# A change to a kernel

A Trainium2 kernel in raw Bass. Each change is traced through the code before it is run; then its result is given, and at the end why.

## The inputs

From the reference program:

~~~python
D_MODEL = 1024
BATCH = 1
SEQ = 256
DEPTH = 2
N_MIXERS = 2
N_CONV_LAYERS = (DEPTH + 1) // 2
N_ATTN_LAYERS = DEPTH // 2
D_FF = 2816
CONV_WIDTH = 31
DIFF_HEAD_DIM = 64
N_DIFF_HEADS = D_MODEL // (2 * DIFF_HEAD_DIM)
Q_BLOCK = 128
EPS = 1e-6
kernel_name = "hybrid_conformer_conv_diff_attn_macaron"
_drawn_inputs = setup_inputs
def setup_inputs(seed: int = 0) -> dict:
    key = jax.random.key(seed)
    ks = jax.random.split(key, 24)
    D, F, W, H, d = D_MODEL, D_FF, CONV_WIDTH, N_DIFF_HEADS, DIFF_HEAD_DIM
    NC, NA = N_CONV_LAYERS, N_ATTN_LAYERS
    nrm = lambda k, shape, s: jax.random.normal(k, shape, jnp.float32) * s
    gain = lambda k, shape: 1.0 + nrm(k, shape, 0.02)
    return {
        "x": nrm(ks[0], (BATCH, SEQ, D), 1.0),
        "ffn_norm": gain(ks[1], (DEPTH, 2, D)),
        "ffn_w_in": nrm(ks[2], (DEPTH, 2, D, 2 * F), D ** -0.5),
        "ffn_w_out": nrm(ks[3], (DEPTH, 2, F, D), F ** -0.5),
        "mix_norm": gain(ks[4], (DEPTH, D)),
        "conv_w_in": nrm(ks[5], (NC, D, 2 * D), D ** -0.5),
        "conv_b_in": nrm(ks[6], (NC, 2 * D), 0.02),
        "conv_dw": nrm(ks[7], (NC, W, D), W ** -0.5),
        "conv_dw_b": nrm(ks[8], (NC, D), 0.02),
        "conv_ln_g": gain(ks[9], (NC, D)),
        "conv_ln_b": nrm(ks[10], (NC, D), 0.02),
        "conv_w_out": nrm(ks[11], (NC, D, D), D ** -0.5),
        "conv_b_out": nrm(ks[12], (NC, D), 0.02),
        "attn_w_qkv": nrm(ks[13], (NA, D, 3 * D), D ** -0.5),
        "attn_q_norm": gain(ks[14], (NA, d)),
        "attn_k_norm": gain(ks[15], (NA, d)),
        "attn_lq1": nrm(ks[16], (NA, d), 0.1),
        "attn_lk1": nrm(ks[17], (NA, d), 0.1),
        "attn_lq2": nrm(ks[18], (NA, d), 0.1),
        "attn_lk2": nrm(ks[19], (NA, d), 0.1),
        "attn_subln_g": gain(ks[20], (NA, 2 * d)),
        "attn_w_out": nrm(ks[21], (NA, D, D), D ** -0.5),
    }
def setup_inputs(seed=0):
    import zlib
    import numpy as np
    out = dict(_drawn_inputs(seed))
    spreads = {}
    factors = {'ffn_norm': 3.373,
     'mix_norm': 2.917,
     'conv_b_in': 3.73,
     'conv_ln_g': 3.484,
     'conv_ln_b': 3.742,
     'attn_q_norm': 7.459,
     'attn_k_norm': 7.827,
     'attn_subln_g': 6.488}
    for name, (base, spread) in spreads.items():
        noise = np.random.default_rng([zlib.crc32(name.encode()), seed]).standard_normal(out[name].shape)
        drawn = base * np.exp(spread * noise) if base else spread * noise
        out[name] = __import__('jax').numpy.asarray(drawn.astype(out[name].dtype))
    for name, factor in factors.items():
        out[name] = (out[name] * factor).astype(out[name].dtype)
    return out
~~~

## The kernel

This version passes the check below. Parts that the changes do not touch are left out, as marked.

~~~python
import math
from contextlib import ExitStack
import numpy as np
import concourse.bass as bass
from concourse import mybir
ALU = mybir.AluOpType
ACT = mybir.ActivationFunctionType
F32 = mybir.dt.float32
F32R = mybir.dt.float32r
AX_X = mybir.AxisListType.X
P = 128
D = 1024
T = 256
TT = T // P
KT = D // P
F = 2816
W = 31
PAD = W - 1
# ... lines 19 to 27 left out
BANK = 512
# ... lines 29 to 38 left out
ROWS = W + 3
# ... lines 40 to 46 left out
STAGES = [("ffn", 0, 0, FCH), ("conv", 0, 0, 2 * D // BANK), ("ffn", 0, 1, FCH),
# ... lines 48 to 73 left out
SC_SLOTS = 3
# ... lines 75 to 77 left out
TAPS_DONE = [VK * W - EARLY - 2, VK * W - EARLY - 1, VK * W]
def trunk(nc, x, ffn_norm, mix_norm, conv_b_in, conv_b_out,
          attn_q_norm, attn_k_norm, attn_lq1, attn_lk1, attn_lq2, attn_lk2, attn_subln_g,
          shape_first, shape_dist, conv_table, conv_diags, units, out):
    with ExitStack() as ctx:
        def sb(name, shape, dt=F32):
            return ctx.enter_context(nc.sbuf_tensor(name, shape, dt))
        def sem(name):
            return ctx.enter_context(nc.semaphore(name))
# ... lines 87 to 90 left out
        xg = sb("xg", [P, TT, D])
        gain = sb("gain", [P, 2, D])
        a_hi = sb("a_hi", [P, KT, T], F32R)
        a_lo = sb("a_lo", [P, KT, T], F32R)
        h_hi = sb("h_hi", [P, 2, 2, T], F32R)
        h_lo = sb("h_lo", [P, 2, 2, T], F32R)
        hs = sb("hs", [P, 2, TT, CH])
        hid, sil = hs[:, 0, :, :], hs[:, 1, :, :]
        first = sb("first", [P, P + KT])
        ident = first[:, 0:P]
        gain0 = first[:, P:P + KT]
# ... lines 102 to 109 left out
        acc = ctx.enter_context(nc.psum_tensor("acc", [P, 4, BANK], F32))
        pg = ctx.enter_context(nc.psum_tensor("pg", [P, 2, BANK], F32))
        pt = ctx.enter_context(nc.psum_tensor("pt", [P, 2, BANK], F32))
# ... lines 113 to 116 left out
        up = mix[:, at:at + VK * (PAD + T)].rearrange("p (k n) -> p k n", k=VK)
        at += VK * (PAD + T)
        up2 = mix[:, at:at + GROUPS * (LAG + P)].rearrange("p (g n) -> p g n", g=GROUPS)
        at += GROUPS * (LAG + P)
        cv = mix[:, at:at + KT * T].rearrange("p (k n) -> p k n", k=KT)
        at += KT * T
        cv2 = cv[:, VK:KT, :].rearrange("p k (h n) -> p (k h) n", h=2)
        table = mix[:, at:at + KT * ROWS + GROUPS]
        chan = mix[:, at:at + KT * ROWS].rearrange("p (k w) -> p k w", k=KT)
# ... lines 126 to 134 left out
        ln_v, ln_r, ln_b = mix[:, at:at + 2], mix[:, at + 2:at + 4], mix[:, at + 4:at + 6]
# ... lines 136 to 139 left out
        b_in = xg
        hT = cv[:, 0:2, :]
        at = 0
        qT = mix[:, at:at + H * T].rearrange("p (h n) -> p h n", h=H)
        at += H * T
        kT = mix[:, at:at + H * T].rearrange("p (h n) -> p h n", h=H)
        at += H * T
# ... lines 147 to 149 left out
        aT = spread[:, 0:AT_SLOTS * T].rearrange("p (s b n) -> p s b n", s=AT_SLOTS, b=TT)
        sc = spread[:, AT_SLOTS * T:(AT_SLOTS + 2 * SC_SLOTS) * T].rearrange("p (s c n) -> p s c n", s=SC_SLOTS, c=2)
        bias = hs[:, 1, :, :]
# ... lines 153 to 170 left out
        def score_banks(n):
            return acc if n < TURNOVER else pg
# ... lines 173 to 201 left out
        acc_done = sem("acc_done")
# ... lines 203 to 217 left out
        ln_b_set = sem("ln_b_set")
        ln_done = [sem(f"ln_done{j}") for j in range(KT // 2)]
        n_turned = sem("n_turned")
        act_done = sem("act_done")
        s_hi_done = sem("s_hi_done")
        s_lo_done = sem("s_lo_done")
# ... lines 224 to 231 left out
        q_placed = sem("q_placed")
        sc_done = sem("sc_done")
        mx_done = sem("mx_done")
        ex_done = sem("ex_done")
        pr_done = sem("pr_done")
        p_turned = sem("p_turned")
        p_placed = sem("p_placed")
        o_done = sem("o_done")
        osq_done = sem("osq_done")
        on_done = sem("on_done")
        on_turned = sem("on_turned")
        o_hi_done = sem("o_hi_done")
        o_lo_done = sem("o_lo_done")
        block = ctx.enter_context(nc.Block())
        def sums(g):
            return acc[:, 2 + g % 2, 0:P]
        def by_tensor(s, c):
            return c == FCH - 1 or s == 0 and c < FIRST_CHUNKS
        def out_factors(of, g, t):
            h0, count = OUT_GROUPS[g]
            return of[:, t, h0:h0 + count]
        def out_heads(of, g):
            h0, count = OUT_GROUPS[g]
            return of[:, h0 % GROUP * P:(h0 % GROUP + count) * P]
        def first_turn(block, k):
            if block == 0:
                return (pt[:, 0, 0:P], pt[:, 1, 0:P], acc[:, 1, 0:P], acc[:, 3, 0:P])[k]
            cols = slice(k % 2 * P, (k % 2 + 1) * P)
            return (pg[:, k // 2, cols], pt[:, k // 2, cols], acc[:, 1 + k // 2 * 2, cols])[block - 1]
# ... lines 261 to 269 stand in the diff
                if n >= RAW:
                    sp.wait_ge(lo_done, 2 * (n - RAW + 1))
                sp.dma_start(raw[n % RAW][:, :], units[n]).then_inc(raw_ready[n % RAW], 16)
            def load_quarter(n, k):
                cols = slice(k * BANK, (k + 1) * BANK)
                sp.dma_start(raw[n][:, cols], units[n][:, cols]).then_inc(quarter_ready[n][k], 16)
            def load_x(half, t):
                cols = slice(half * BANK, (half + 1) * BANK)
                sp.dma_start(xs[:, t, cols], x[0, t * P:(t + 1) * P, cols]).then_inc(x_loaded[half][t], 16)
            load_x(0, 0)
            load_quarter(0, 0)
            load_quarter(0, 1)
            load_x(0, 1)
            load_quarter(0, 2)
            load_quarter(0, 3)
            load_x(1, 0)
            load_x(1, 1)
            for k in range(4):
                load_quarter(1, k)
            for n in range(PIECED, UNITS):
                load(n)
            for half in range(2):
                for t in range(TT):
                    sp.wait_ge(x_ready, 4 * 5 + 2 * half + t + 1)
                    sp.dma_start(out[0, t * P:(t + 1) * P, half * BANK:(half + 1) * BANK],
                                 xs[:, t, half * BANK:(half + 1) * BANK]).then_inc(out_stored, 16)
            sp.wait_ge(out_stored, 16 * 4)
        @block.gpsimd
        def _(pool):
# ... lines 299 to 305 left out
            def set_bias(h):
                if h >= 2:
                    pool.wait_ge(mx_done, 2 * h - 2)
                nc.gpsimd.tensor_scalar(bias[:, h % 2, :], dist, -2.0 ** (-8.0 * (h + 1) / H), None, ALU.mult).then_inc(bias_set, 1)
# ... lines 310 to 313 left out
            for n, (kind, a, t) in enumerate(POWERS):
                src, dst = {"turn": lambda: (msq[:, a, :], rstd[:, a, :]), "ln": lambda: (ln_v, ln_r),
# ... lines 316 to 329 left out
                nc.gpsimd.tensor_tensor(dst, src, exponent[:, 0:src.shape[-1]], ALU.pow).then_inc(power_done, 1)
                if kind == "qk" and t == 1:
                    for h in ([2], [3], [4, 5, 6, 7], [])[a]:
                        set_bias(h)
                if kind == "turn" and a == 0:
                    pool.wait_ge(hi_done, 2 * 8)
                    load_gain(1)
                    pool.dma_start(dist[:, :], shape_dist).then_inc(dist_loaded, 16)
                    pool.dma_start(table, conv_table).then_inc(table_loaded, 16)
                    pool.dma_start(b_out, conv_b_out[0].partition_broadcast(P)).then_inc(b_out_loaded, 16)
                if kind == "turn" and a < 4:
                    if a:
                        pool.wait_ge(xg_ready, 4 * a)
                    load_gain(a + 2)
                if kind == "turn" and a == 0:
                    for h in range(DIAG_RING):
                        load_diags(h)
                if kind == "turn" and a == CONV:
                    for h in range(DIAG_RING, HALVES):
                        load_diags(h)
                if kind == "turn" and a == CONV + 1:
                    pool.wait_ge(x_ready, 4 * (CONV + 1))
                    with nc.allow_non_contiguous_dma(reason="per-feature vectors, once"):
                        for c in range(2):
                            for b, v in enumerate((attn_q_norm, attn_k_norm)):
                                pool.dma_start(gq[c * DH:(c + 1) * DH, b:b + 1],
                                               v[0].rearrange("(d a) -> d a", a=1)).then_inc(at_loaded, 16)
                        pool.dma_start(gs, attn_subln_g[0].rearrange("(d a) -> d a", a=1)).then_inc(at_loaded, 16)
                    for b, v in enumerate((attn_lq1, attn_lk1, attn_lq2, attn_lk2)):
                        pool.dma_start(lam4[:, b, :], v[0].partition_broadcast(P)).then_inc(at_loaded, 16)
        @block.tensor
# ... lines 361 to 373 stand in the diff
                        mm.then_inc(ends, 1)
            def first_unit(n, part, banks, hooks={}, i=0, norm=None):
                early = norm == 0
                if n >= 4:
                    unit_ready(n, i)
                hi, lo = w_hi[n % RING], w_lo[n % RING]
                pieces = [(k, t) for k in range(4) for t in range(TT)]
                if early:
                    pieces.sort(key=lambda piece: (piece[0] // 2, piece[1]))
                elif norm is not None:
                    pieces.sort(key=lambda piece: piece[1])
                for j, (k, t) in enumerate(pieces):
                    if j in hooks:
                        hooks[j]()
                    if early:
                        block = 2 * part + t
                        if k == 3:
                            pe.wait_ge(a_lo_done, block + 1)
                        else:
                            pe.wait_ge(tile_lo_done, 3 * block + k + 1)
                    elif norm is not None and k == 0:
                        pe.wait_ge(a_lo_done, 4 * norm + 2 * part + t + 1)
                    if early and k % 2 == 0:
                        pe.wait_ge(even_lo_done, 2 * n + k // 2 + 1)
                    elif n < 4:
                        pe.wait_ge(lo_done, 2 * n + k // 2 + 1)
                    kt = 4 * part + k
                    cols = slice(k * BANK, (k + 1) * BANK)
                    tok = slice(t * P, (t + 1) * P)
# ... lines 403 to 409 stand in the diff
                    s_hi, s_lo = left(k)
                    tok = slice(t * P, (t + 1) * P)
# ... lines 412 to 418 stand in the diff
                            if h == t == 1 and s + 1 < len(STAGES):
                                turn(s + 1, 0, 0)
                            for k in range(2):
                                part(k, t, (h,), k == 1, h == t == k == 0)
                else:
                    pieces = [(k, t) for k in range(2) for t in range(TT)]
                    if by_tile:
                        pieces.sort(key=lambda piece: piece[1])
                    for j, (k, t) in enumerate(pieces):
                        if j in hooks:
                            hooks[j]()
                        part(k, t, (0, 1), False, j == 0)
            def turn(r, half, t):
                if r:
                    pe.wait_ge(xg_ready, 4 * (r - 1) + 2 * half + t + 1)
                else:
                    pe.wait_ge(x_loaded[half][t], 16)
                if half:
                    pe.wait_ge(a_lo_done, 4 * r + t + 1)
                for k in range(4):
                    mm = pe.transpose(pt[:, t, k * P:(k + 1) * P] if r else first_turn(2 * half + t, k),
                                      (xg if r else xs)[:, t, half * BANK + k * P:half * BANK + (k + 1) * P], ident)
                mm.then_inc(turned, 1)
            def warm_up(count):
                for _ in range(count):
                    pe.matmul(pg[:, 0, :], h_hi[:, 0, 0, 0:P], h_hi[:, 0, :, :].rearrange("p k n -> p (k n)"),
                              start=True, stop=True)
            def enter(s, banks):
                if s == 0:
                    first_unit(0, 0, banks, {1: lambda: turn(0, 0, 1), 3: lambda: turn(0, 1, 0), 5: lambda: turn(0, 1, 1)}, norm=0)
                    first_unit(1, 1, banks, norm=0)
                    return
                turn(s, 0, 1)
                first_unit(UNIT0[s], 0, banks, {5: lambda: turn(s, 1, 0), 6: lambda: turn(s, 1, 1)}, norm=s)
                first_unit(UNIT0[s] + 1, 1, banks, norm=s)
            def ffn(s):
                f, u, o0 = FFN0[s], UNIT0[s], OUT0[s]
                banks = [pg[:, t, :] for t in range(TT)]
                banks0 = [acc[:, 2 * t, :] for t in range(TT)]
                def turn_gated(c):
                    pe.wait_ge(chunk_out, 2 * (o0 + c + 1))
                    for k in range(2):
                        for t in range(TT):
                            mm = pe.transpose(pt[:, 0, (2 * k + t) * P:(2 * k + t + 1) * P],
# ... lines 463 to 466 left out
                def left(slot):
                    return lambda k: (h_hi[:, slot, k, :], h_lo[:, slot, k, :])
                enter(s, banks0)
                def chunk(c, i, first):
# ... lines 471 to 474 left out
                    first_unit(n + 1, 1, banks, {3: lambda: turn_gated(0)} if first and by_tensor(s, 0) else {}, i)
                    hidden_ready(c - 1, i)
                    second_unit(s, n + 2, left((c - 1) % 2), first, False, {2: lambda: turn_gated(c)} if by_tensor(s, c) else {}, i)
# ... lines 478 to 485 left out
                second_unit(s, u + 32, left((FCH - 1) % 2), False, True)
            def a_left(w):
                return lambda k: (a_hi[:, 2 * w + k, :], a_lo[:, 2 * w + k, :])
            def conv(s):
                u, c0 = UNIT0[s], CHUNK0[s]
                chunks = STAGES[s][3]
                def turn_u(c):
# ... lines 493 to 495 left out
                    for k in range(2):
                        for t in range(TT):
                            mm = pe.transpose(pt[:, c % 2, (2 * k + t) * P:(2 * k + t + 1) * P],
                                              hid[:, t, k * P:(k + 1) * P], ident)
                    mm.then_inc(u_turned, 1)
                for c in range(chunks):
                    banks = [(acc if c % 2 else pg)[:, t, :] for t in range(TT)]
# ... lines 503 to 520 left out
                def turn_group(g):
# ... lines 522 to 524 left out
                    return pe.transpose(by_parity(k // 2)[:, :, at:at + PC], cv2[:, g, :], ident)
                def turn_tile(k):
                    pe.wait_ge(tap_done, TAPS_DONE[k])
                    for i in range(2):
                        mm = pe.transpose(by_parity(k // 2)[:, i, k % 2 * P:(k % 2 + 1) * P],
                                          cv[:, k, :].rearrange("p (m i) -> p i m", i=2)[:, i, :], ident)
# ... lines 531 to 534 left out
                turn_u(chunks - 1)
# ... lines 536 to 539 left out
                for g in (2, 3):
                    turn_group(g)
                taps(7)
                turn_group(4)
                turn_group(5).then_inc(c_turned, 1)
                taps(8)
                turn_group(6)
                turn_tile(0)
                turn_tile(1).then_inc(c_turned, 1)
                turn_group(0)
                turn_group(1)
                turn_tile(2).then_inc(c_turned, 1)
                taps(9)
                turn_group(7)
                turn_group(8)
                turn_group(9).then_inc(c_turned, 1)
                def norm_back(j):
                    pe.wait_ge(ln_done[j], 2)
                    for k in range(2):
                        for i in range(2):
                            mm = pe.transpose(norm_turn(2 * j + k)[:, i * P:(i + 1) * P],
                                              xg[:, i, (2 * j + k) * P:(2 * j + k + 1) * P], ident)
                    mm.then_inc(n_turned, 1)
                def keep_warm(count):
                    spare = w_hi[(u + 2 * chunks) % RING]
                    for _ in range(count):
                        pe.matmul(acc[:, 1, :], spare[:, 0:P], spare[:, 0:BANK], start=True, stop=True)
                unit_ready(u + 2 * chunks)
# ... lines 568 to 582 stand in the diff
                u = UNIT0[s]
                reads = ({}, {})
                def pt_free(bank):
                    for name, reader in (("q", q_placed), ("p", p_placed), ("v", o_placed), ("o", o_lo_done)):
                        if name in reads[bank]:
                            pe.wait_ge(reader, reads[bank][name])
                def turn_q(m, t):
                    pe.wait_ge(qn_done, TT * m + t + 1)
                    pt_free(t)
                    for k in range(GROUP):
                        mm = pe.transpose(pt[:, t, k * P:(k + 1) * P],
                                          xg[:, 0, t * BANK + k * P:t * BANK + (k + 1) * P], ident)
                    mm.then_inc(q_turned, 1)
                    reads[t]["q"] = TT * m + t + 1
                def scores(n):
                    h, t = divmod(n, TT)
                    keys = (t + 1) * P
                    if h % PAIR == 0 and t == 0:
                        pe.wait_ge(q_placed, 2 * (h // PAIR + 1))
                    if n == TURNOVER:
                        pe.wait_ge(qkv_out, 2 * (Q_AND_K[3] + 1))
                    if n >= 1:
                        pe.wait_ge(mx_done, n)
                    for c in range(2):
                        d = slice(c * DH, (c + 1) * DH)
                        mm = pe.matmul(score_banks(n)[:, c, 0:keys], qT[d, h, t * P:(t + 1) * P],
                                       kT[d, h, 0:keys], start=True, stop=True)
                    mm.then_inc(sc_done, 1)
                def turn_p(n):
                    pe.wait_ge(pr_done, n + 1)
                    pt_free(0)
                    for b in range(n % TT + 1):
                        mm = pe.transpose(pt[:, 0, b * P:(b + 1) * P], sc[:, n % SC_SLOTS, 0, b * P:(b + 1) * P], ident)
                    mm.then_inc(p_turned, 1)
                    reads[0]["p"] = n + 1
                def values(n):
# ... lines 619 to 622 left out
                    for b in range(t + 1):
                        mm = pe.matmul(pt[:, 1, 0:P], aT[:, n % AT_SLOTS, b, :], vv[:, b, h * P:(h + 1) * P],
# ... lines 625 to 627 left out
                def turn_o(g, t):
                    pe.wait_ge(on_done, TT * g + t + 1)
                    pt_free(t)
                    for k in range(OUT_GROUPS[g][1]):
                        mm = pe.transpose(pt[:, t, k * P:(k + 1) * P], out_heads(o_sb[:, t, :], g)[:, k * P:(k + 1) * P], ident)
                    mm.then_inc(on_turned, 1)
                    reads[t]["o"] = TT * g + t + 1
                hooks = {(3, 0): lambda: turn_q(0, 0), (3, 2): lambda: turn_q(0, 1), (3, 6): lambda: scores(0),
# ... lines 636 to 648 left out
                for c in range(6):
                    banks = [(acc[:, 2 + t, :] if c % 2 else pg[:, t, :]) for t in range(TT)]
# ... lines 651 to 655 left out
                    for part in range(2):
                        first_unit(u + 2 * c + part, part, banks,
                                   {at: do for (unit, at), do in hooks.items() if unit == 2 * c + part})
# ... lines 659 to 663 left out
                second_unit(s, u + 12, a_left(0), True, False,
                            {1: lambda: (values(8), scores(15)), 2: lambda: (values(9), turn_p(13)), 3: lambda: (values(10), turn_p(14))})
                second_unit(s, u + 13, a_left(1), False, False,
# ... lines 667 to 669 left out
                second_unit(s, u + 14, a_left(2), False, False,
                            {1: lambda: turn_o(1, 1), 2: lambda: (turn_o(2, 0), pe.wait_ge(o_lo_done, 4)), 3: lambda: turn_o(2, 1)}, by_tile=True)
                pe.wait_ge(o_lo_done, 6)
                second_unit(s, u + 15, a_left(3), False, True)
# ... lines 674 to 681 left out
        def _(act):
            def round_half(n, half, i=0):
# ... lines 684 to 688 left out
                nc.scalar.copy(w_hi[n % RING][:, cols], raw[n % RAW][:, cols]).then_inc(hi_done, 1)
            def tick(n, i=0, mid=None):
                if n + AHEAD < UNITS:
                    round_half(n + AHEAD, 0, i)
                if mid is not None:
# ... lines 694 to 696 left out
            def turn(r, half, t):
                act.wait_ge(turned, 4 * r + 2 * half + t + 1)
                nc.scalar.copy(a_hi[:, 4 * half:4 * half + 4, t * P:(t + 1) * P],
                               pt[:, t, :].rearrange("p (k n) -> p k n", k=4)).then_inc(a_hi_done, 1)
# ... lines 701 to 717 left out
            def ffn(s):
                f, u, c0 = FFN0[s], UNIT0[s], CHUNK0[s]
                def gate(c, i=0):
                    for t in range(TT):
                        act.wait_ge(chunk_done, 2 * (c0 + c) + t + 1 + i * 4)
                        src = pg[:, t, 0:CH] if c else acc[:, 2 * t, 0:CH]
                        nc.scalar.activation(sil[:, t, :], src, ACT.Silu,
                                             scale=rstd[:, s, t:t + 1]).then_inc(silu_done, 1)
                def hidden(c, i=0):
                    act.wait_ge(hid_turned, FCH * f + c + 1 + i * 2)
                    nc.scalar.copy(h_hi[:, c % 2, :, :].rearrange("p k n -> p (k n)"),
                                   pt[:, 0, :] if by_tensor(s, c) else hT.rearrange("p k n -> p (k n)")).then_inc(h_hi_done, 1)
                if s == 0:
                    def tile(half, t, k):
                        act.wait_ge(turned, 2 * half + t + 1)
                        kt = 4 * half + k
                        nc.scalar.activation(a_hi[:, kt, t * P:(t + 1) * P], first_turn(2 * half + t, k), ACT.Copy,
                                             scale=gain0[:, kt:kt + 1]).then_inc(a_hi_done if k == 3 else tile_hi_done, 1)
                    def quarter(n, k):
                        act.wait_ge(quarter_ready[n][k], 16)
                        cols = slice(k * BANK, (k + 1) * BANK)
                        nc.scalar.copy(w_hi[n][:, cols], raw[n][:, cols]).then_inc(hi_done if k % 2 else even_hi_done, 1)
                    act.wait_ge(warm_set, 1)
                    nc.scalar.activation(warm, h_hi[:, 0, 0, 0:1].bitcast(F32), ACT.Silu)
# ... lines 742 to 793 left out
            def conv(s):
                u, c0 = UNIT0[s], CHUNK0[s]
                chunks = STAGES[s][3]
                def place(c):
                    act.wait_ge(u_turned, c + 1)
                    for k in (2 * c, 2 * c + 1):
                        src = pt[:, c % 2, k % 2 * T:(k % 2 + 1) * T]
                        if k < VK:
                            mm = nc.scalar.copy(up[:, k, PAD:PAD + T], src)
                        else:
                            for half in range(2):
                                for i in range(2):
                                    mm = nc.scalar.copy(up2[i * PC:(i + 1) * PC, 2 * (k - VK) + half, LAG:LAG + P],
                                                        src[half * PC:(half + 1) * PC, :].rearrange("p (m i) -> p i m", i=2)[:, i, :])
                        mm.then_inc(u_placed, 1)
                def sigmoids(c):
                    for t in range(TT):
                        act.wait_ge(ab_done, 2 * c + t + 1)
                        nc.scalar.activation(sg[:, t, :], ab[:, t, CH:2 * CH], ACT.Sigmoid).then_inc(sig_done, 1)
                def take(g):
                    act.wait_ge(diag_used, 2 * (g + 1))
                    nc.scalar.activation(cv2[:, g, :], sums(g), ACT.Identity, bias=group_b[:, g:g + 1]).then_inc(cv_taken, 1)
                act.wait_ge(table_loaded, 16)
                enter(s)
                for c in range(chunks):
                    if c:
                        tick(u + 2 * c, 0, lambda: place(c - 1))
                    tick(u + 2 * c + 1)
                    if c < chunks - 1:
                        sigmoids(c)
                sigmoids(chunks - 1)
                take(0)
                take(1)
                place(chunks - 1)
                for g in range(2, GROUPS):
                    take(g)
                    if g in (4, 6):
                        round_half(u + 2 * chunks + AHEAD, (g - 4) // 2)
# ... lines 832 to 848 stand in the diff
                    tick(u + 2 * chunks + w)
            def attn(s):
                u, c0 = UNIT0[s], CHUNK0[s]
                def take(c, t):
                    act.wait_ge(chunk_done, 2 * (c0 + c) + t + 1)
                    src = acc[:, 2 + t, :] if c % 2 else pg[:, t, :]
                    if c in VALUES:
                        nc.scalar.activation(vv[:, t, VALUES.index(c) * BANK:(VALUES.index(c) + 1) * BANK], src, ACT.Copy,
                                             scale=rstd[:, s, t:t + 1]).then_inc(qkv_out, 1)
                        return
                    m = Q_AND_K.index(c)
                    if m:
                        act.wait_ge(q_turned, TT * (m - 1) + t + 1)
                    nc.scalar.activation(xg[:, 0, t * BANK:(t + 1) * BANK], src, ACT.Copy, scale=rstd[:, s, t:t + 1])
                    nc.scalar.activation(xg[:, 1, t * BANK:(t + 1) * BANK], src, ACT.Square,
                                         scale=rstd[:, s, t:t + 1]).then_inc(qkv_out, 1)
                def place_q(m, t):
                    if m == t == 0:
                        act.wait_ge(at_loaded, 16 * 9)
                    act.wait_ge(q_turned, TT * m + t + 1)
                    for a, dst in enumerate((qT, kT)):
                        mm = nc.scalar.activation(dst[:, PAIR * m:PAIR * (m + 1), t * P:(t + 1) * P],
                                                  pt[:, t, a * CH:(a + 1) * CH].rearrange("p (k n) -> p k n", k=PAIR), ACT.Copy,
                                                  scale=gq[:, a:a + 1])
                    mm.then_inc(q_placed, 1)
                def exps(n):
                    keys = (n % TT + 1) * P
                    act.wait_ge(mx_done, n + 1)
                    for c in range(2):
                        mm = nc.scalar.activation(sc[:, n % SC_SLOTS, c, 0:keys], sc[:, n % SC_SLOTS, c, 0:keys], ACT.Exp, scale=-1.0,
                                                  bias=mx[:, n % SC_SLOTS, c:c + 1], accum_out=sm[:, n % SC_SLOTS, c:c + 1])
                    mm.then_inc(ex_done, 1)
                def place_p(n):
# ... lines 882 to 885 left out
                    nc.scalar.copy(aT[:, n % AT_SLOTS, :, :].rearrange("p b n -> p (b n)")[:, 0:keys],
                                   pt[:, 0, 0:keys]).then_inc(p_placed, 1)
                def place_o(n):
# ... lines 889 to 891 left out
                    nc.scalar.activation(o_sb[:, t, k * P:(k + 1) * P], pt[:, 1, 0:P], ACT.Copy,
                                         scale=rs[:, n % 8, 0:1]).then_inc(o_placed, 1)
                def squares(g, t):
# ... lines 895 to 898 left out
                    nc.scalar.activation(out_heads(xg[:, 1, t * BANK:(t + 1) * BANK], g), out_heads(o_sb[:, t, :], g),
                                         ACT.Square).then_inc(osq_done, 1)
                def round_o(g, t):
                    h0, count = OUT_GROUPS[g]
                    act.wait_ge(on_turned, TT * g + t + 1)
                    nc.scalar.activation(a_hi[:, h0:h0 + count, t * P:(t + 1) * P],
                                         pt[:, t, 0:count * P].rearrange("p (k n) -> p k n", k=count), ACT.Copy,
                                         scale=gs).then_inc(o_hi_done, 1)
# ... lines 907 to 1018 left out
            act.dma_start(first[:, :], shape_first).then_inc(first_loaded, 16)
# ... lines 1020 to 1022 left out
        def _(dve):
# ... lines 1024 to 1035 left out
            def tick(n, i=0, mid=None):
                if n + AHEAD < UNITS:
                    rest_half(n + AHEAD, 0, i)
                if mid is not None:
# ... lines 1040 to 1042 left out
            def update(r, half, t, scale):
                cols = slice(half * BANK, (half + 1) * BANK)
                dve.wait_ge(acc_done, 4 * (r - 1) + 2 * half + t + 1)
                nc.vector.scalar_tensor_tensor(out=xs[:, t, cols], in0=acc[:, 2 * t + half, :], scalar=scale,
                                               in1=xs[:, t, cols], op0=ALU.mult, op1=ALU.add).then_inc(x_ready, 1)
            def times_gain(r, half, t):
# ... lines 1049 to 1051 left out
                nc.vector.tensor_tensor(xg[:, t, cols], xs[:, t, cols], gain[:, r % 2, cols], ALU.mult).then_inc(xg_ready, 1)
            def turn_rest(r, half, t):
                dve.wait_ge(a_hi_done, 4 * r + 2 * half + t + 1)
                dst = (slice(None), slice(4 * half, 4 * half + 4), slice(t * P, (t + 1) * P))
                nc.vector.tensor_tensor(a_lo[dst], pt[:, t, :].rearrange("p (k n) -> p k n", k=4),
                                        a_hi[dst].bitcast(F32), ALU.subtract).then_inc(a_lo_done, 1)
# ... lines 1058 to 1061 left out
            def enter(s, scale):
                if s == 0:
                    def tile(half, t, k):
                        block, kt = 2 * half + t, 4 * half + k
# ... lines 1066 to 1071 left out
                        nc.vector.scalar_tensor_tensor(out=a_lo[:, kt, tok], in0=first_turn(block, k),
                                                       scalar=gain0[:, kt:kt + 1], in1=a_hi[:, kt, tok].bitcast(F32),
# ... lines 1074 to 1111 left out
                for t in range(TT):
                    update(s, 0, t, scale)
                    times_gain(s, 0, t)
                for t in range(TT):
                    update(s, 1, t, scale)
# ... lines 1117 to 1126 left out
            def ffn(s):
                f, u, c0, o0 = FFN0[s], UNIT0[s], CHUNK0[s], OUT0[s]
                def gated(c, i=0):
                    for t in range(TT):
                        dve.wait_ge(silu_done, 2 * (FCH * f + c) + t + 1 + i * 4)
                        src = pg[:, t, CH:2 * CH] if c else acc[:, 2 * t, CH:2 * CH]
# ... lines 1133 to 1143 left out
                def hidden(c, i=0):
                    dve.wait_ge(h_hi_done, FCH * f + c + 1 + i * 2)
                    nc.vector.tensor_tensor(h_lo[:, c % 2, :, :].rearrange("p k n -> p (k n)"),
                                            pt[:, 0, :] if by_tensor(s, c) else hT.rearrange("p k n -> p (k n)"),
# ... lines 1148 to 1175 left out
            def conv(s):
                u, c0 = UNIT0[s], CHUNK0[s]
                chunks = STAGES[s][3]
                def glu(c):
                    src = acc if c % 2 else pg
# ... lines 1181 to 1191 left out
                def tap(k, j):
                    if j == 0:
                        dve.wait_ge(u_placed, k + 1)
                        mm = nc.vector.tensor_scalar(cv[:, k, :], up[:, k, 0:T], chan[:, k, 0:1], chan[:, k, W:W + 1],
                                                     ALU.mult, ALU.add)
                    else:
                        dve.wait_ge(tap_done, tapped[k])
                        mm = nc.vector.scalar_tensor_tensor(out=cv[:, k, :], in0=up[:, k, j:j + T], scalar=chan[:, k, j:j + 1],
                                                            in1=cv[:, k, :], op0=ALU.mult, op1=ALU.add)
# ... lines 1201 to 1223 left out
                    tap(1, j)
                    tap(2, j - EARLY)
                tick(u + 5)
                glu(3)
                for j in range(2 * EARLY, W):
                    tap(0, j)
                    tap(1, j)
                    tap(2, j - EARLY)
                for j in range(W - EARLY, W):
                    tap(2, j)
                assert tapped[:VK] == TAPS_DONE
                def stats(j):
                    for i in range(2):
                        mm = nc.vector.bn_stats(bn[:, i, j, :], by_parity(j)[:, i, :])
                    return mm
                for n, j in enumerate((2, 0, 1, 3)):
                    dve.wait_ge(c_turned, n + 1)
                    mm = stats(j)
                    if n == 0:
                        tick(u + 6)
                    if n == 2:
                        tick(u + 7)
                link(mm)
                for i in range(2):
                    mm = nc.vector.bn_aggr(mv[:, i, :], bn[:, i, :, :])
                link(mm)
                nc.vector.tensor_scalar(ln_v, mv[:, :, 1], EPS, None, ALU.add).then_inc(mean_done, 1)
                power_ready("ln", 0, 0)
# ... lines 1252 to 1265 stand in the diff
                norm(3)
                for kt in range(2, KT):
                    rest(kt)
                for w in range(3):
                    tick(u + 2 * chunks + w)
            def attn(s):
                u = UNIT0[s]
                def lambdas():
                    dve.wait_ge(at_loaded, 16 * 9)
                    link(nc.vector.tensor_scalar(gq[:, 0:1], gq[:, 0:1], DH ** -0.5, None, ALU.mult))
                    for a in range(2):
                        link(nc.vector.tensor_tensor(lprod, lam4[:, 2 * a, :], lam4[:, 2 * a + 1, :], ALU.mult))
                        mm = nc.vector.reduce_sum(lsum[:, a:a + 1], lprod, AX_X)
                        if a == 0:
                            link(mm)
                    mm.then_inc(lam_sum, 1)
                def groups(src, t, n):
                    return src[:, t, :].rearrange("p (g d) -> p g d", d=n)
                def halves(a):
                    return xg[:, a, :].rearrange("p (t n) -> p t n", t=TT)
                def norm(scaled, factors, n, done):
                    g = factors.shape[-1]
                    factors = factors.rearrange("p (g a) -> p g a", a=1).to_broadcast([P, g, n])
                    scaled = scaled.rearrange("p (g d) -> p g d", d=n)
                    nc.vector.tensor_tensor(scaled, scaled, factors, ALU.mult).then_inc(done, 1)
                def mean_squares(squared, g, n, under):
                    link(nc.vector.reduce_sum(g, squared.rearrange("p (g d) -> p g d", d=n), AX_X))
                    nc.vector.tensor_scalar(g, g, under / n, under * EPS, ALU.mult, ALU.add).then_inc(mean_done, 1)
# ... lines 1294 to 1296 left out
                def norm_qk(m, t):
                    power_ready("qk", m, t)
                    norm(halves(0)[:, t, :], grr[:, t, :], DH, qn_done)
# ... lines 1300 to 1302 left out
                def norm_out(g, t):
                    power_ready("out", g, t)
                    norm(out_heads(o_sb[:, t, :], g), out_factors(grro, g, t), P, on_done)
                def biased(n):
# ... lines 1307 to 1312 left out
                    for c in range(2):
                        mm = nc.vector.tensor_tensor_reduce(
                            sc[:, n % SC_SLOTS, c, 0:keys], score_banks(n)[:, c, 0:keys], bias[:, h % 2, 2 * P - keys:2 * P],
# ... lines 1316 to 1327 left out
                def rest_o(g, t):
                    h0, count = OUT_GROUPS[g]
                    dve.wait_ge(o_hi_done, TT * g + t + 1)
                    dst = (slice(None), slice(h0, h0 + count), slice(t * P, (t + 1) * P))
                    nc.vector.scalar_tensor_tensor(out=a_lo[dst], in0=pt[:, t, 0:count * P].rearrange("p (k n) -> p k n", k=count),
                                                   scalar=gs, in1=a_hi[dst].bitcast(F32), op0=ALU.mult,
# ... lines 1334 to 1436 left out
def weight_units(ffn_w_in, ffn_w_out, conv_w_in, conv_w_out, attn_w_qkv, attn_w_out):
# ... lines 1438 to 1445 left out
    for s, (kind, layer, which, chunks) in enumerate(STAGES):
        u = UNIT0[s]
        if kind == "ffn":
            first, second = halves(ffn_w_in[layer, which]), pairs(ffn_w_out[layer, which])
            out[u:u + 2] = first[0]
            out[u + 2:u + 32:3], out[u + 3:u + 32:3] = first[1:, 0], first[1:, 1]
            out[u + 4:u + 32:3], out[u + 32] = second[:-1], second[-1]
        else:
            first = halves(conv_w_in[0]) if kind == "conv" else banks(attn_w_qkv[0])
            out[u:u + 2 * chunks] = first.reshape(-1, P, UNIT)
            out[u + 2 * chunks:u + 2 * chunks + KT // 2] = pairs(conv_w_out[0] if kind == "conv" else attn_w_out[0])
    return out
def conv_layouts(dw, dw_b, ln_g, ln_b):
    per = np.concatenate([dw, dw_b[None], ln_g[None], ln_b[None]], axis=0)
    per = per.T.reshape(KT, P, ROWS).transpose(1, 0, 2).reshape(P, KT * ROWS)
    late = dw_b[VK * P:].reshape(GROUPS, PC).T
    table = np.concatenate([per, np.concatenate([late, late], axis=0)], axis=1)
    taps = dw[::-1, VK * P:].reshape(W, GROUPS, PC)
    spread = np.zeros((GROUPS, 2, PC, 2 * SHIFTS, PC), np.float32)
    c = np.arange(PC)
    for q in range(W):
# ... lines 1467 to 1470 left out
def kernel(**inputs):
# ... lines 1472 to 1480 left out
    gain0 = np.asarray(inputs["ffn_norm"])[0, 0].reshape(KT, P).T
    first = np.ascontiguousarray(np.concatenate([np.eye(P, dtype=np.float32), gain0], axis=1))
    for name, a in (("in_first", first), ("in_dist", np.where(away < 0, FAR, away).astype(np.float32))):
# ... lines 1484 to 1493 left out
    y = nc.dram_tensor("out_y", (1, T, D), F32, kind="ExternalOutput").ap()
    trunk(nc, *args, y)
    return run(nc, [arrays], core_ids=[0]).results[0]["out_y"]
~~~

## The check

Each version is built for the chip and then run in the instruction-level simulator with its race detector on. The run must end, and the outputs must be finite and agree with the reference within bounds. A version can fail by a data race, a semaphore race, a deadlock, NaN or inf, wrong values, a read of memory that it has not written, or a refusal by the build. The simulator fills memory that was never written with NaN and refuses most reads of bytes that still belong to an earlier tile. The race detector takes semaphore waits and drains, with what follows from them, as order. Queue order serves between TensorE's matmuls and transposes, except in the row-tile case below; on another engine it does not order a compute instruction's write after an earlier compute instruction's read, whatever the distance. It also counts as data races, when nothing orders them, two engines on one PSUM bank and 32-partition quadrant, reads included; two matmuls from different row tiles of one tiling mode into one bank and quadrant; and two Pool instructions in which different Q7 cores both read or both write the same 16 partitions, the cores being counted from each operand's start partition. A wait on an engine's compute instruction covers its earlier compute instructions. Most reads of SBUF or PSUM bytes last written under another tensor's name are refused, padding included.

## Change 1, to the kernel above

~~~diff
--- before.py
+++ after.py
@@ -261,9 +261,7 @@
         def by_parity(j):
             return (pg, pt)[j // 2][:, j % 2, :].rearrange("p (i n) -> p i n", i=2)
         def norm_turn(kt):
-            if kt < 2:
-                return acc[:, 2 * kt, 0:T]
-            return (pg[:, 1, :], pt[:, 0, :], pt[:, 1, :])[kt // 2 - 1][:, kt % 2 * T:(kt % 2 + 1) * T]
+            return (pg, pt)[kt // 4][:, kt // 2 % 2, kt % 2 * T:(kt % 2 + 1) * T]
         @block.sync
         def _(sp):
             def load(n):
@@ -361,13 +359,15 @@
         def _(pe):
             def unit_ready(n, i=0):
                 pe.wait_ge(lo_done, 2 * (n + 1) + i * 2 * RING)
-            def products(dst, stat_hi, stat_lo, moves, first, last, begins, ends=None):
+            def products(dst, stat_hi, stat_lo, moves, first, last, begins, ends=None, rests=None):
                 for j, (m_hi, _) in enumerate(moves):
                     mm = pe.matmul(dst[j], stat_hi, m_hi, start=first, stop=False)
                     if begins and j == 0:
                         mm.then_inc(unit_begun, 1)
                 for j, (_, m_lo) in enumerate(moves):
                     pe.matmul(dst[j], stat_hi, m_lo, start=False, stop=False)
+                if rests is not None:
+                    pe.wait_ge(s_lo_done, rests)
                 for j, (m_hi, _) in enumerate(moves):
                     mm = pe.matmul(dst[j], stat_lo, m_hi, start=False, stop=last)
                     if ends is not None:
@@ -403,7 +403,7 @@
                     end = kt == KT - 1
                     products([banks[t]], a_hi[:, kt, tok], a_lo[:, kt, tok], [(hi[:, cols], lo[:, cols])],
                              kt == 0, end, j == 0, chunk_done if end else None)
-            def second_unit(s, n, left, first, last, hooks={}, i=0, by_tile=False):
+            def second_unit(s, n, left, first, last, hooks={}, i=0, by_tile=False, rests=None):
                 unit_ready(n, i)
                 hi, lo = w_hi[n % RING], w_lo[n % RING]
                 def part(k, t, halves, end, begins):
@@ -412,7 +412,8 @@
                     moves = [(hi[:, k * D + h * BANK:k * D + (h + 1) * BANK],
                               lo[:, k * D + h * BANK:k * D + (h + 1) * BANK]) for h in halves]
                     products([acc[:, 2 * t + h, :] for h in halves], s_hi[:, tok], s_lo[:, tok], moves,
-                             first and k == 0, end, begins, acc_done if end else None)
+                             first and k == 0, end, begins, acc_done if end else None,
+                             rests + k if rests is not None and t == 0 else None)
                 if last:
                     for h in range(2):
                         for t in range(TT):
@@ -568,15 +569,14 @@
                 keep_warm(13)
                 norm_back(0)
                 norm_back(1)
-                keep_warm(3)
+                keep_warm(1)
                 for w in range(KT // 2 - 1):
-                    hooks = {0: lambda w=w: pe.wait_ge(s_lo_done, 2 * w + 1), 2: lambda w=w: pe.wait_ge(s_lo_done, 2 * w + 2)}
+                    hooks = {0: lambda w=w: pe.wait_ge(s_hi_done, 2 * w + 1), 2: lambda w=w: pe.wait_ge(s_hi_done, 2 * w + 2)}
                     if w == 0:
-                        hooks[1] = lambda: pe.wait_ge(act_done, 2)
                         hooks[3] = lambda: norm_back(2)
                     if w == 1:
                         hooks[1] = lambda: norm_back(3)
-                    second_unit(s, u + 2 * chunks + w, a_left(w), w == 0, False, hooks)
+                    second_unit(s, u + 2 * chunks + w, a_left(w), w == 0, False, hooks, rests=2 * w + 1)
                 pe.wait_ge(s_lo_done, KT)
                 second_unit(s, u + 2 * chunks + KT // 2 - 1, a_left(KT // 2 - 1), False, True)
             def attn(s):
@@ -832,17 +832,16 @@
                 nc.scalar.activation(warm, chan[:, 0, 0:1], ACT.Silu)
                 act.wait_ge(power_done, POWER_AT["ln", 0, 0] + 1)
                 act.wait_ge(ln_b_set, 1)
-                for i in range(2):
-                    nc.scalar.activation(xg[:, i, T:2 * T], by_parity(1)[:, i, :], ACT.Identity,
-                                         bias=ln_b[:, i:i + 1], scale=ln_r[:, i:i + 1]).then_inc(ln_done[1], 1)
+                for j in range(2):
+                    nc.scalar.activation(xg[:, 1, j * T:(j + 1) * T], by_parity(j)[:, 1, :], ACT.Identity,
+                                         bias=ln_b[:, 1:2], scale=ln_r[:, 1:2]).then_inc(ln_done[j], 1)
                 def silu(kt):
                     if kt % 2 == 0:
                         act.wait_ge(n_turned, kt // 2 + 1)
-                    nc.scalar.activation(cv[:, kt, :].rearrange("p (m i) -> p i m", i=2),
-                                         norm_turn(kt).rearrange("p (i m) -> p i m", i=2),
-                                         ACT.Silu, bias=chan[:, kt, W + 2:W + 3], scale=chan[:, kt, W + 1:W + 2]).then_inc(act_done, 1)
-                    act.wait_ge(act_done, kt + 1)
-                    nc.scalar.copy(a_hi[:, kt, :], cv[:, kt, :]).then_inc(s_hi_done, 1)
+                    for dst, done in ((a_hi, s_hi_done), (cv, act_done)):
+                        nc.scalar.activation(dst[:, kt, :].rearrange("p (m i) -> p i m", i=2),
+                                             norm_turn(kt).rearrange("p (i m) -> p i m", i=2),
+                                             ACT.Silu, bias=chan[:, kt, W + 2:W + 3], scale=chan[:, kt, W + 1:W + 2]).then_inc(done, 1)
                 for kt in range(KT):
                     silu(kt)
                 for w in range(1, 4):
@@ -1252,14 +1251,16 @@
                 nc.vector.scalar_tensor_tensor(out=ln_b, in0=mv[:, :, 0], scalar=-1.0, in1=ln_r,
                                                op0=ALU.mult, op1=ALU.mult).then_inc(ln_b_set, 1)
                 def norm(j):
-                    for i in range(2):
+                    for i in range(1 if j < 2 else 2):
                         nc.vector.tensor_scalar(xg[:, i, j * T:(j + 1) * T], by_parity(j)[:, i, :], mv[:, i, 0:1],
                                                 ln_r[:, i:i + 1], ALU.subtract, ALU.mult).then_inc(ln_done[j], 1)
                 def rest(kt):
                     dve.wait_ge(s_hi_done, kt + 1)
+                    dve.wait_ge(act_done, kt + 1)
                     nc.vector.tensor_tensor(a_lo[:, kt, :], cv[:, kt, :], a_hi[:, kt, :].bitcast(F32),
                                             ALU.subtract).then_inc(s_lo_done, 1)
                 norm(0)
+                norm(1)
                 norm(2)
                 rest(0)
                 rest(1)
~~~

### Trace

1. The hunks, in order.
 - `norm_turn` moves: kt 0..3 now lie in `pg` banks 0 and 1, kt 4..7 in `pt` banks 0 and 1. It used `acc` banks 0 and 2 for kt 0 and 1.
 - `products` gains `rests`, a wait on `s_lo_done` before the `stat_lo` matmuls.
 - `second_unit` takes `rests` and passes `rests + k` when t is 0.
 - The `conv` tensor loop: `keep_warm(3)` becomes 1, hooks 0 and 2 wait on `s_hi_done`, and the `act_done, 2` hook goes.
 - ACT normalises the i=1 half of j=0 and j=1 instead of both halves of j=1.
 - `silu` writes `a_hi` and `cv` by two Silu activations. The self-wait on `act_done` goes.
 - DVE `norm(j)` for j<2 covers only i=0, `norm(1)` is added, and `rest` waits also on `act_done`.

2. `norm_turn` by hand: `(pg, pt)[kt // 4][:, kt // 2 % 2, ...]`.
 - kt=0 gives `pg` bank 0 columns 0:256, and kt=1 the same bank at 256:512.
 - kt=3 gives `pg` bank 1 at 256:512.
 - kt=4 gives `pt` bank 0, and kt=7 `pt` bank 1 at 256:512.
 - kt 2..7 match the old map, so only pair 0 moved. It now overwrites `by_parity(0)`, which is `pg` bank 0.

3. Can `norm_back(0)` overwrite `pg` bank 0 before its readers finish? It has `pe.wait_ge(ln_done[0], 2)`. The increments of `ln_done[0]` are one from DVE `norm(0)` with i=0 and one from the ACT loop with j=0. The value 2 needs both. The earlier bn_stats reads precede the DVE increment. For pair 1, `ln_done[1]` gets one from `norm(1)` and one from ACT j=1, again 2. For pairs 2 and 3, DVE still gives two each. These counts close, and no other combination reaches 2.

4. Is `xg` complete for the transposes? Pair 0 reads `xg[:, i, 0:256]` in two 128-column pieces. i=0 comes from DVE and i=1 from ACT. Pair 1 reads columns 256:512, likewise covered. Each half has one writer, so there is no overlap in SBUF.

5. Values of the ACT half: it computes `ln_r*x + ln_b` with `ln_b[:, 1:2]` and `ln_r[:, 1:2]`, where `ln_b = -mean*ln_r`. DVE computes `(x - mean)*ln_r`. These are the same function, and index 1 is right for i=1. The [P, 1] operands are legal.

6. Which PSUM banks do the two engines read at the same time? ACT j=0 reads `by_parity(0)[:, 1, :]`. `by_parity(0)` is `pg[:, 0, :]` viewed as "p (i n) -> p i n" with i=2. BANK is 512 fp32, 2048 bytes, so both i halves are in one 2 KiB bank: i=0 is bytes 0..1023 and i=1 is bytes 1024..2047. DVE `norm(0)` reads `by_parity(0)[:, 0, :]`, the same bank on all 128 partitions. For j=1 both engines read `pg` bank 1 in the same way.

7. Does anything order those reads?
 - ACT waits `act.wait_ge(power_done, POWER_AT["ln", 0, 0] + 1)` and `act.wait_ge(ln_b_set, 1)`. `ln_b_set` is incremented by the DVE instruction directly before `norm(0)`, so it orders nothing about `norm(0)` itself.
 - DVE enters `norm(0)` with no wait on ACT in the printed lines. Its increment goes to `ln_done[0]`, which ACT does not wait on before j=0.
 - ACT's increment of `ln_done[0]` is waited on only by `pe` in `norm_back`.
 
 So the ACT j=0 read and the DVE `norm(0)` read of `pg` bank 0 are unordered. ACT j=1 against `norm(1)` is unordered too.

8. Does reading different columns excuse it? The Trainium skill's page on PSUM says that two engines on one bank and 32-partition quadrant at once raise `PSUM_COLLISION`, ScalarE read against VectorE read included, even on disjoint columns, with wrong data for the readers. The check also counts reads. In the former arrangement ACT took only `pg` bank 1, while DVE took `pg` bank 0, `pt` bank 0 and `pt` bank 1, so no bank was shared. The fault is new here.

9. The `rests` waits. For w=0, `rests=1`. The pieces run (k,t) = (0,0), (0,1), (1,0), (1,1).
 - At (0,0), hook 0 waits `s_hi_done` 1 and the lo matmul waits `s_lo_done` 1.
 - At (1,0), hook 2 waits `s_hi_done` 2, then `s_lo_done` 2.
 - At w=2, `rests=5`, and the waits are 5 and 6.
 - The last unit has `s_lo_done` at KT=8 ahead of it.
 
 At t=1 the same k was already covered at t=0. ACT gives one `s_hi_done` per kt and DVE one `s_lo_done`, so the counts fit.

10. The removed `act_done, 2` hook. It kept the `start=True` matmuls into `acc` bank 2 behind ACT's reads of the old kt 0 and 1 turns. Those turns have left `acc`, so that hazard is gone. Bank 1 of `acc` is still written by `keep_warm`, on the same engine and by full-row matmuls. The ACT reads of `sums(g)` precede the Silu in ACT order, and PE has waited on ACT's later `s_hi_done`, which covers them.

11. `silu`: both activations read `norm_turn(kt)` after `n_turned` reaches `kt // 2 + 1`. The `cv` copy no longer feeds `a_hi`, so the dropped self-wait has no dependent read. `rest(kt)` reads `a_hi` and `cv`, and waits `s_hi_done` and `act_done` at kt+1, so both are written. `a_hi` is F32R, written by an activation as in `round_o`. `a_hi + a_lo` still restores the value held in `cv`.

12. Can it deadlock? `norm(1)` needs only `ln_r` and `pg` bank 1. PE waits on `ln_done[1]`, then `s_lo_done` 1, which needs `rest(0)`, itself after `norm(2)`. `norm(2)` needs nothing from PE beyond `c_turned`. `norm(3)` precedes `norm_back(3)`, and `rest(1)` waits only on kt=1, already turned. No cycle appears.

13. Weighing. Counts, values and progress all close. The pair in steps 6 and 7 does not: ACT and DVE read `pg` bank 0, then bank 1, with no semaphore between them, on every schedule. The forecast is a data race reported as a PSUM bank conflict in the conv layer norm.

Verdict before the run: it fails with a data race (chance of passing: 3 in 100).

### Result

The version failed with a data race.

~~~text
PsumBankConflict: PSUM bank conflict (core 0): Activation READ(pg) and the earlier DVE READ(pg) both use PSUM bank 4, partitions 0-31, and nothing orders them: the earlier instruction is DVE instruction #396 and engine Activation is only synchronized with DVE instructions through #395.
Prior Instruction I-6213 : DVE TensorScalarPtr out=[dt.float32@xg_set:[[2048, 128], [1, 256]]] in=[dt.float32@pg_set:[[1024, 128], [1, 256]], dt.float32@mix_set+6714:[[7552, 128], [1, 1]], dt.float32@mix_set+6720:[[7552, 128], [1, 1]]] op0=AluOpType.subtract reverse0=False op1=AluOpType.mult reverse1=False apply_transpose=False is_tensor_scalar_addr=False is_scalar_tensor_tensor=False is_tensor_tensor_scan=False negate_second_output=False  update:S[ln_done0]++1
Current Instruction I-4720 : ACT Activation wait:S[ln_b_set]>=1 out=[dt.float32@xg_set+1024:[[2048, 128], [1, 256]]] in=[dt.float32@pg_set+256:[[1024, 128], [1, 256]], dt.float32@mix_set+6723:[[7552, 128], [1, 1]], dt.float32@mix_set+6721:[[7552, 128], [1, 1]], 0] func=ActivationFunctionType.Identity  update:S[ln_done0]++1
~~~

## Trying a fix

Steps 6 and 7 found it: DVE #396 is the `norm(0)` read at `pg_set`, Activation's the j=0 read at `pg_set+256`; `ln_b_set` covers DVE only through #395. Bank 5, for j=1, has the same slip. A repair that keeps the split and the banks must order both pairs; opposite bank orders with crossed `ln_done` waits do so.

~~~diff
--- before.py
+++ after.py
@@ -833,5 +833,7 @@
                 act.wait_ge(power_done, POWER_AT["ln", 0, 0] + 1)
                 act.wait_ge(ln_b_set, 1)
-                for j in range(2):
+                for j in (1, 0):
+                    if j == 0:
+                        act.wait_ge(ln_done[0], 1)
                     nc.scalar.activation(xg[:, 1, j * T:(j + 1) * T], by_parity(j)[:, 1, :], ACT.Identity,
                                          bias=ln_b[:, 1:2], scale=ln_r[:, 1:2]).then_inc(ln_done[j], 1)
@@ -1261,4 +1263,5 @@
                                             ALU.subtract).then_inc(s_lo_done, 1)
                 norm(0)
+                dve.wait_ge(ln_done[1], 1)
                 norm(1)
                 norm(2)
~~~

ACT takes bank 1 while DVE takes bank 0; each then waits for the other's first increment before changing banks. Each engine's own increment on the awaited semaphore follows its wait, so count 1 is unambiguous, and PE still needs 2. Neither first read waits on the other engine's, so no cycle arises. The remaining risk is a second fault in the moved turns or the new Silu pair, hidden by the first. Chance of passing: 87 in 100.

The patched version passed the check.

The run confirms that the crossed waits pass the simulator's check; the patched version was not run on a chip. They cure the fault: each shared bank gets an order between its two readers, and the split between ACT and DVE stays. Given up is overlap within a bank, and `norm(2)` in `pt` bank 0 now also stands behind `dve.wait_ge(ln_done[1], 1)`; it could stand in front of that wait. No run tested either wait alone.

## Why change 1 failed

The rule is in the stated check and in the message: two engines on one PSUM bank and 32-partition quadrant need an order, reads included. Before the change no wait was needed between these reads, since each bank had one reading engine at this point.

On a chip the kernel's result would likely be harmed when the reads overlap: step 8 gives the PSUM page's account of such reads, and the run would likely complete with status 1004.

The trace in hindsight. The forecast was right, and steps 6 and 7 decided it. Step 12 has one false phrase: "`norm(1)` needs only `ln_r` and `pg` bank 1"; it also reads `mv[:, i, 0:1]`, which DVE wrote earlier, so the absence of a cycle stands. In the patched version `norm(1)` also waits for ACT's j=1 increment, which comes first in the ACT loop and needs nothing from `norm(0)`, so again no cycle appears. The failing run does not settle steps 9 to 11. The double Silu, the `rests` waits and `rest` with both waits stand unchanged in the patched version, whose pass supports them in the simulator.

To carry over. When PSUM accesses are re-split between engines, map each engine's slice to its bank and quadrant. Accesses by two engines to one bank and 32-partition quadrant need an order, by a semaphore wait or by what follows from waits already there, even when both only read and their columns are disjoint.
